# A change to a kernel

A Trainium2 kernel in Tile. Each change is traced through the code before it is run; then its result is given, and at the end why.

## The inputs

From the reference program:

~~~python
D_MODEL = 1024
BATCH = 1
SEQ = 1024
DEPTH = 1
N_META = 16
GRID_W = 64
EPS = 1e-6
MLA_HEADS = 8
MLA_NOPE = 128
MLA_ROPE = 64
MLA_V = 128
MLA_Q_RANK = 256
MLA_KV_RANK = 256
MLA_WIDTH = MLA_HEADS * MLA_V
ROPE_BASE = 10000.0
Q_BLOCK = 128
NA_HEADS = 16
NA_HEAD_DIM = 64
NA_WIDTH = NA_HEADS * NA_HEAD_DIM
NA_WIN_R = 8
NA_WIN_C = 16
D_INNER = MLA_WIDTH + NA_WIDTH
IN_SIZES = (MLA_Q_RANK, MLA_KV_RANK, MLA_ROPE, MLA_WIDTH, NA_WIDTH, NA_WIDTH, NA_WIDTH, NA_WIDTH)
D_IN_PROJ = sum(IN_SIZES)
kernel_name = "hybrid_mla_neighbourhood_attention_encoder_layer"
_drawn_inputs = setup_inputs
def setup_inputs(seed: int = 0) -> dict:
    key = jax.random.key(seed)
    ks = jax.random.split(key, 20)
    f32 = jnp.float32
    def nrm(k, shape, scale):
        return jax.random.normal(k, shape, f32) * scale
    def gain(k, shape):
        return 1.0 + 0.05 * jax.random.normal(k, shape, f32)
    return {
        "x": jax.random.normal(ks[0], (BATCH, SEQ, D_MODEL), f32),
        "meta_tokens": nrm(ks[1], (N_META, D_MODEL), 1.0),
        "norm_w": gain(ks[2], (DEPTH, D_MODEL)),
        "w_in": nrm(ks[3], (DEPTH, D_MODEL, D_IN_PROJ), D_MODEL ** -0.5),
        "q_lat_norm_w": gain(ks[4], (DEPTH, MLA_Q_RANK)),
        "kv_lat_norm_w": gain(ks[5], (DEPTH, MLA_KV_RANK)),
        "w_uq": nrm(ks[6], (DEPTH, MLA_Q_RANK, MLA_HEADS * (MLA_NOPE + MLA_ROPE)), MLA_Q_RANK ** -0.5),
        "w_ukv": nrm(ks[7], (DEPTH, MLA_KV_RANK, MLA_HEADS * (MLA_NOPE + MLA_V)), MLA_KV_RANK ** -0.5),
        "mla_qn_w": gain(ks[8], (DEPTH, MLA_NOPE)),
        "mla_qpe_w": gain(ks[9], (DEPTH, MLA_ROPE)),
        "mla_kn_w": gain(ks[10], (DEPTH, MLA_NOPE)),
        "mla_kpe_w": gain(ks[11], (DEPTH, MLA_ROPE)),
        "na_q_norm_w": gain(ks[12], (DEPTH, NA_HEAD_DIM)),
        "na_k_norm_w": gain(ks[13], (DEPTH, NA_HEAD_DIM)),
        "na_rel_bias": nrm(ks[14], (DEPTH, NA_HEADS, 2 * NA_WIN_R - 1, 2 * NA_WIN_C - 1), 0.5),
        "na_meta_bias": nrm(ks[15], (DEPTH, NA_HEADS, N_META), 0.5),
        "w_out": nrm(ks[16], (DEPTH, D_INNER, D_MODEL), D_INNER ** -0.5),
    }
def setup_inputs(seed=0):
    import zlib
    import numpy as np
    out = dict(_drawn_inputs(seed))
    spreads = {}
    factors = {'norm_w': 7.907,
     'q_lat_norm_w': 8.0,
     'kv_lat_norm_w': 8.0,
     'mla_qn_w': 8.0,
     'mla_qpe_w': 8.0,
     'mla_kn_w': 8.0,
     'mla_kpe_w': 8.0,
     'na_q_norm_w': 8.0,
     'na_k_norm_w': 8.0,
     'na_meta_bias': 5.907}
    for name, (base, spread) in spreads.items():
        noise = np.random.default_rng([zlib.crc32(name.encode()), seed]).standard_normal(out[name].shape)
        drawn = base * np.exp(spread * noise) if base else spread * noise
        out[name] = jnp.asarray(drawn.astype(out[name].dtype))
    for name, factor in factors.items():
        out[name] = (out[name] * factor).astype(out[name].dtype)
    return out
~~~

## The kernel

This version passes the check below. Parts that the changes do not touch are left out, as marked.

~~~python
from contextlib import ExitStack
import numpy as np
import concourse.bass as bass
import concourse.tile as tile
from concourse import mybir
from concourse._compat import with_exitstack
from concourse.masks import make_identity
F32 = mybir.dt.float32
F32R = mybir.dt.float32r
AF = mybir.ActivationFunctionType
ALU = mybir.AluOpType
AX = mybir.AxisListType
PSUM = bass.MemoryType.PSUM
DRAM = bass.MemoryType.DRAM
P = 128
D = 1024
NC = D // P
NT = 8
NM = 16
H = 8
NPAIR = 8
ROWS, COLS = 16, 64
WR, WC = 8, 16
NB = 24
EPS = 1e-6
MASK = 1e30
BIG = 3e38
SCALE = 192.0 ** -0.5
WI = 400
WE = 272
KS = 144
L = 1040
SB = ((0, 348), (348, 346), (694, 346))
def f(ap):
    return ap.bitcast(F32)
def bc(ap, shape):
    return ap.to_broadcast(shape)
@with_exitstack
def hybrid_layer(ctx, tc, x, meta, norm_w, w_na, w_g, w_lat, lat_w, w_uq, w_ukv, vec128, qpe_w, kpe_w,
                 na_w, rel_bias, meta_bias, w_out, c_rope, c_ropem, c_sel, c_rowmask, c_imask, out):
    nc = tc.nc
    ctx.enter_context(tc.manual_schedule(engines={mybir.EngineType.PE}))
    V, S, G, T = nc.vector, nc.scalar, nc.gpsimd, nc.tensor
    const = ctx.enter_context(tc.tile_pool(name="const", bufs=1))
    dram = ctx.enter_context(tc.tile_pool(name="dram", bufs=1, space=DRAM))
    ident = const.tile([P, P], F32, name="ident")
    make_identity(nc, ident)
    mhalf = const.tile([P, 16], F32, name="mhalf")
    G.memset(mhalf, -0.5)
    def load(ap, shape, name, pool=const):
        t = pool.tile(shape, F32, name=name)
        nc.sync.dma_start(t, ap)
        return t
    def load_bc(ap, n, name, pool=const):
        t = pool.tile([P, n], F32, name=name, bufs=1)
        nc.sync.dma_start(t, bass.AP(tensor=ap.tensor, offset=ap.offset, ap=[[0, P], [1, n]]))
        return t
    base_d = dram.tile([16, P, NB * ROWS], F32, name="base_d")
    g_d = dram.tile([16, P, D], F32, name="g_d")
    y_d = dram.tile([16, P, D], F32, name="y_d")
    small = ctx.enter_context(tc.tile_pool(name="small", bufs=5))
    def rstd(ss, n, cnt, np_=P, E=G):
        v = small.tile([P, n], F32, name="rs_v", tag=f"rs_v{n}")[:np_]
        y = small.tile([P, n], F32, name="rs_y", tag=f"rs_y{n}")[:np_]
        t = small.tile([P, n], F32, name="rs_t", tag=f"rs_t{n}")[:np_]
# ... lines 66 to 75 left out
        return y
    def lo_of(dst, src, hi, eng=V):
        eng.tensor_tensor(dst, src, f(hi), op=ALU.subtract)
    def mm(o, l, r, start, stop):
        T.matmul(o, lhsT=l, rhs=r, start=start, stop=stop, skip_group_check=True)
    def tr(o, i):
        T.transpose(out=o, in_=i, identity=ident[: i.shape[0], : i.shape[0]])
    wp = ctx.enter_context(tc.tile_pool(name="wp", bufs=2))
    hctx = ctx.enter_context(ExitStack())
    hp = hctx.enter_context(tc.tile_pool(name="hp", bufs=1))
    pctx = hctx.enter_context(ExitStack())
    psA = pctx.enter_context(tc.tile_pool(name="psA", bufs=2, space=PSUM))
    MW = 32 + NM
    hM = hp.tile([P, NC, MW], F32R, name="hM")
    G.memset(f(hM), 0.0)
    h0ctx = hctx.enter_context(ExitStack())
    hp0 = h0ctx.enter_context(tc.tile_pool(name="hp0", bufs=1))
    hT = [pl.tile([P, NC, 512], F32R, name=f"hT{i}") for i, pl in enumerate((hp0, hp))]
    hTl = [pl.tile([P, NC, 512], F32R, name=f"hTl{i}") for i, pl in enumerate((hp0, hp))]
    def bank(tag):
        t = "st" if tag in ("s", "tr") else tag
        return psA.tile([P, 512], F32, name=f"ps_{tag}", tag=t, bufs=4 if t == "st" else 2)
    def h_of(t, lo):
        if t == NT:
            return hM[:, :, 32:] if lo else hM[:, :, :NM]
        return (hTl if lo else hT)[t // 4][:, :, t % 4 * P:(t % 4 + 1) * P]
    def w_split(src, width, engs=(G, G), dst=None, pool=None, parts=False):
        wf = (pool or wp).tile([P, 2, 384], F32, name="wnf", bufs=1 if pool else 2)[:, :, :width]
        nc.sync.dma_start(wf, src)
        if dst is None:
            wh = wp.tile([P, 2, 384], F32R, name="wnh", bufs=6)[:, :, :width]
            wl = wp.tile([P, 2, 384], F32R, name="wnl", bufs=6)[:, :, :width]
# ... lines 108 to 116 left out
        return wh, wl
    def w_load(src, width, engs=(G, G), parts=False):
        hi, lo = [], []
        for k in range(4):
            wh, wl = w_split(src(k), width, engs, parts=parts)
            hi.append(wh)
            lo.append(wl)
        return (lambda c: hi[c // 2][:, c % 2, :]), (lambda c: lo[c // 2][:, c % 2, :])
    def proj(acc, t, w, s0, s1, c0=0, c1=NC):
        for c in range(c0, c1):
            if t == NT:
                mm(acc[:MW], hM[:, c, :], w[0](c)[:, s0:s1], c == 0, False)
                mm(acc[:NM], hM[:, c, :NM], w[1](c)[:, s0:s1], False, c == NC - 1)
                continue
            for a, b in ((0, 0), (0, 1), (1, 0)):
                mm(acc, h_of(t, a)[:, c, :], w[b](c)[:, s0:s1],
                   c == 0 and a == 0 and b == 0, c == NC - 1 and a == 1)
    def meta_sum(dst, acc):
        S.copy(dst, acc[32:MW])
        V.tensor_tensor(dst, acc[:NM], dst, op=ALU.add)
    gctx = ExitStack()
    gp = gctx.enter_context(tc.tile_pool(name="gp", bufs=2))
    sctx = ExitStack()
    sp = sctx.enter_context(tc.tile_pool(name="setup", bufs=2))
    hn, xs = {}, {}
    def x_load(t):
        n = P if t < NT else NM
        xs[t] = sp.tile([P, D], F32, name="xt", bufs=4)[:n]
        nc.sync.dma_start(xs[t], x[t * P:t * P + n, :] if t < NT else meta)
    def h_norm(t):
        n = P if t < NT else NM
        xt = xs.pop(t)
        sq = sp.tile([P, D], F32, name="sq", bufs=1)[:n]
        ss = small.tile([P, 1], F32, name="ss1")[:n]
        S.activation(sq, xt, AF.Square, accum_out=ss)
        r = rstd(ss, 1, 1.0 / D, n)
        h = sp.tile([P, D], F32, name="h", bufs=3)[:n]
        V.scalar_tensor_tensor(h, xt, r[:, 0:1], nwb[:n], op0=ALU.mult, op1=ALU.mult)
        hn[t] = h
    def h_tr(t):
        n = P if t < NT else NM
        h = hn.pop(t)
        for hf in range(2):
            ps = bank("tr" if hf else "o").rearrange("p (c q) -> p c q", c=4)[:, :, :n]
            for c in range(4):
                tr(ps[:, c, :], h[:, (hf * 4 + c) * P:(hf * 4 + c + 1) * P])
            cs = slice(hf * 4, hf * 4 + 4)
            dh = h_of(t, False)[:, cs, :]
            dl = h_of(t, True)[:, cs, :]
            S.copy(dh, ps)
            lo_of(dl, ps, dh)
    def gate(blk, w, s0, hf):
        acc = bank("acc" if hf else "s")
        ts_ = slice(hf * 512, hf * 512 + 512)
        for c in range(NC):
            mm(acc, w[0](c)[:, s0:s0 + P], hT[hf][:, c, :], c == 0, False)
            mm(acc, w[0](c)[:, s0:s0 + P], hTl[hf][:, c, :], False, False)
            mm(acc, w[1](c)[:, s0:s0 + P], hT[hf][:, c, :], False, c == NC - 1)
        th = gp.tile([P, 512], F32, name="th")
        S.activation(th, acc, AF.Tanh, scale=0.5)
        g2 = gp.tile([P, 512], F32, name="g2")
        V.scalar_tensor_tensor(g2, th, 1.0, acc, op0=ALU.add, op1=ALU.mult)
        nc.sync.dma_start(g_d[blk, :, ts_], g2)
    def g_load(gr, engs=(G, G)):
        w = min(384, 2048 - gr * 384)
        return w_load(lambda k: w_g[:, 2 * k:2 * k + 2, gr * 384:gr * 384 + w], w, engs)
# ... lines 183 to 208 left out
    sp1 = sctx.enter_context(tc.tile_pool(name="setup1", bufs=1))
# ... lines 210 to 212 left out
    selr = sp1.tile([120, ROWS, P], F32R, name="selr")
    S.copy(selr, sel)
    rmask = load(c_rowmask, [P, ROWS], "rmask", sp1)
    rb = sp1.tile([120, 16, NB], F32, name="rb")
# ... lines 217 to 219 left out
    rbh = sp1.tile([120, 16, NB], F32R, name="rbh")
    rbl = sp1.tile([120, 16, NB], F32R, name="rbl")
    S.copy(rbh, rb)
    lo_of(rbl, rb, rbh)
    base = sp1.tile([P, 16, NB, ROWS], F32, name="base")
    def rope_tab(dst, wb, cs, n, nt):
        for k in range(4):
            wi = (0, 1, 1, 0)[k]
            G.tensor_tensor(dst[:n, :nt, k, :], cs[:n, :nt, (0, 0, 2, 1)[k], :],
                            wb[:n, None, wi * 32:wi * 32 + 32].to_broadcast([n, nt, 32]), op=ALU.mult)
    def rope(dst, src, tab, n, nh, pool, E=G):
        tmp = pool.tile([P, nh, 64], F32, name="rope_t", tag=f"rope_t{nh}", bufs=2)[:n]
        tb = lambda k0, k1: tab[:, None, k0:k1, :].to_broadcast([n, nh, k1 - k0, 32])
        v4 = lambda a: a.rearrange("p h (k d) -> p h k d", d=32)
        E.tensor_tensor(v4(tmp)[:, :, 0:1, :], v4(src)[:, :, 1:2, :], tb(2, 3), op=ALU.mult)
        E.tensor_tensor(v4(tmp)[:, :, 1:2, :], v4(src)[:, :, 0:1, :], tb(3, 4), op=ALU.mult)
        E.tensor_tensor(v4(src), v4(src), tb(0, 2), op=ALU.mult)
        two = lambda a: a[:, :, None, :].to_broadcast([n, nh, 2, 64])
        E.tensor_tensor(dst, two(src), two(tmp), op=ALU.add)
    tctx = ctx.enter_context(ExitStack())
    tabp = tctx.enter_context(tc.tile_pool(name="tabp", bufs=1, side="right"))
    tabq = tabp.tile([P, NT, 4, 32], F32, name="tabq")
    tabk = hp.tile([P, NT + 1, 4, 32], F32, name="tabk")
# ... lines 243 to 249 left out
    def bias_rows(rk):
        ps = bank("tr" if rk % 2 else "o")[:, :384].rearrange("p (h b) -> p h b", h=16)
        mm(ps, selr[:, rk, :], rbh, True, False)
        mm(ps, selr[:, rk, :], rbl, False, True)
        V.tensor_scalar(base[:, :, :, rk], ps, -1.0, rmask[:, rk:rk + 1], op0=ALU.mult, op1=ALU.add)
    for gr in range(1, 6):
        gw = g_load(gr)
        for b in range(min(3, 16 - 3 * gr)):
            for hf in range(2):
                gate(3 * gr + b, gw, b * P, hf)
                if gr == 2:
                    for k in range(3):
                        rk = (2 * b + hf) * 3 + k
                        if rk < ROWS:
                            bias_rows(rk)
# ... lines 265 to 269 left out
    np1 = nx.enter_context(tc.tile_pool(name="na1", bufs=1, reuse_waits="tile"))
    np2 = nx.enter_context(tc.tile_pool(name="na2", bufs=2, reuse_waits="tile"))
    imask = load(c_imask, [P, WI], "imask", np1)
    metab = load_bc(meta_bias, 16 * NM, "metab", np1).rearrange("p (h m) -> p h m", h=16)
    V.tensor_scalar(metab, metab, -1.0, None, op0=ALU.mult)
    naw = load(na_w, [P, 2], "naw", np1)
    qkwn = np1.tile([P, 1], F32, name="qkw_na")
    V.scalar_tensor_tensor(qkwn, naw[:, 0:1], -0.125, naw[:, 1:2], op0=ALU.mult, op1=ALU.mult)
    PT = {}
    for j in range(2):
        for k in ("hi", "lo"):
            PT[j, k] = np1.tile([P, 4 * 384], F32R, name=f"PT{j}{k}")
    st = {}
    def na_load(p):
        d = st[p] = {}
        d["w"] = w_load(lambda k: w_na[p, :, 2 * k:2 * k + 2, :], 384, (G, G if p else V), True)
    def na_bias(p):
        d = st[p]
        E = G if p else V
        bs = np2.tile([P, 2, NB * ROWS], F32, name="bs", bufs=1)
        nc.sync.dma_start(bs, base_d[2 * p:2 * p + 2].rearrange("h p n -> p h n"))
        bi = np2.tile([P, 2, WI], F32, name="bi")
        b0 = np2.tile([P, 2, WE], F32, name="b0", bufs=1)
        b7 = np2.tile([P, 2, WE], F32, name="b7", bufs=1)
# ... lines 294 to 298 left out
        for o, bb, w in ((0, 0, 128), (144, 8, 128), (288, 16, 112)):
            E.tensor_tensor(bi[:, :, o:o + w], bs[:, :, bb * 16:bb * 16 + w], im[:, :, o:o + w], op=ALU.add)
        E.memset(bi[:, :, 128:144], MASK)
        E.tensor_copy(bi[:, :, 272:288], mb)
# ... lines 303 to 306 left out
    def v_split(dst, src, n):
        s2 = src.rearrange("p (j d) -> p j d", j=2)
        S.copy(dst[:n, 0:4:3, :], s2)
        lo_of(dst[:n, 1:3, :], s2, dst[:n, 0:4:3, :])
    def na_nat(src, n, width):
        g = width // 64
        sq = np2.tile([P, 256], F32, name="sqn")[:n, :width]
        S.activation(sq, src, AF.Square)
        raw = np2.tile([P, 256], F32, name="raw", bufs=4)[:n, :width]
        S.copy(raw, src)
        ss = small.tile([P, g], F32, name="ssn", tag=f"ssn{g}")[:n]
        V.tensor_reduce(ss, sq.rearrange("p (g d) -> p g d", g=g), axis=AX.X, op=ALU.add)
        r = rstd(ss, g, 1.0 / 64, n)
        r3 = raw.rearrange("p (g d) -> p g d", g=g)
        V.tensor_tensor(r3, r3, r[:, :, None].to_broadcast([n, g, 64]), op=ALU.mult)
        return raw
    def k_split(d, ps, slot, mid=None):
        kM = d["kM"].rearrange("p j (t k) -> p j t k", k=KS)
        a, b = slice(0, 64), slice(64, P)
        for j, h_ in enumerate((a, b)):
            S.copy(slot(kM[h_, j]), ps[h_])
        if mid:
            mid()
        for j, (h_, l_) in enumerate(((a, b), (b, a))):
            lo_of(slot(kM[l_, j]), ps[h_], slot(kM[h_, j]))
    def na_meta(p):
        d = st[p]
        d["kM"] = np2.tile([P, 2, NT * KS], F32R, name="kM")
        d["V"], d["q"], d["nat"] = {}, {}, {}
        acc = bank("acc")
        proj(acc[:, :256], NT, d["w"], 128, 384)
        kv = np2.tile([P, 256], F32, name="sqn")[:NM]
        meta_sum(kv, acc[:, :256])
        Vm = np2.tile([NM, 4, 64], F32R, name="Vm")
        v_split(Vm, kv[:, 128:256], NM)
        d["Vm"] = Vm
        d["natm"] = na_nat(kv[:, :128], NM, 128)
    def na_meta_tr(p):
        d = st[p]
        ps = bank("tr")
        tr(ps[:, :NM], d["natm"])
        k_split(d, ps[:, None, :NM].to_broadcast([P, NT, NM]), lambda a: a[:, :, :NM])
    def na_acc(p, t, acc):
        d = st[p]
        d["nat"][t] = na_nat(acc[:, :256], P, 256)
        vt = np2.tile([P, 4, 64], F32R, name="Vt", bufs=8)
        v_split(vt, acc[:, 256:384], P)
        d["V"][t] = vt
    def na_tr(p, t):
        d = st[p]
        nat = d["nat"].pop(t)
        ps = bank("tr")
        tr(ps[:, :P], nat[:, :P])
        tr(ps[:, P:2 * P], nat[:, P:])
        qh = np2.tile([P, P], F32R, name="qh", bufs=4)
        qs = np2.tile([P, 2, P], F32R, name="qs", bufs=4)
        k_split(d, ps[:, P:2 * P], lambda a: a[:, t, NM:],
                lambda: S.activation(qh, ps[:, :P], AF.Copy, scale=qkwn))
        for j, (l_, h_) in enumerate(((slice(0, 64), slice(64, P)), (slice(64, P), slice(0, 64)))):
            V.scalar_tensor_tensor(qs[l_, j], ps[l_, :P], qkwn[l_], f(qh[l_]), op0=ALU.mult, op1=ALU.subtract)
            G.tensor_copy(qs[h_, j], qh[l_])
        d["q"][t] = qh, qs
    def na_vp(p, t):
        d = st[p]
        vp = np2.tile([P, 4, 64], F32R, name="Vp", bufs=3)
        nc.sync.dma_start(f(vp[:NM]), f(d["Vm"]))
        nc.sync.dma_start(f(vp[NM:]), f(d["V"][t + 1][:112]))
        d["Vp", t] = vp
    def edge(t):
        return t in (0, NT - 1)
    def na_qk(p, t):
        d = st[p]
        w = WE if edge(t) else WI
        k0 = KS * max(t - 1, 0) + NM
        bias = d["b0"] if t == 0 else d["b7"] if t == NT - 1 else d["bi"]
        if t % 4 == 0:
            d["sum", t // 4] = small.tile([P, 4, 2], F32, name="nsum", bufs=2)
        for j in range(2):
            rows = slice(64 * j, 64 * j + 64)
            s_ps = bank("s")[:, :w]
            qh, qs = d["q"][t]
            mm(s_ps, qh[rows], d["kM"][rows, j, k0:k0 + w], True, False)
            mm(s_ps, qs[:, j], d["kM"][:, j, k0:k0 + w], False, True)
            sb = np2.tile([P, WI], F32, name="s_sb", bufs=3)[:, :w]
            mn = small.tile([P, 1], F32, name="nmn")
            V.tensor_tensor_reduce(out=sb, in0=s_ps, in1=bias[:, j, :], scale=1.0, scalar=BIG,
                                   op0=ALU.add, op1=ALU.min, accum_out=mn)
            S.activation(sb, sb, AF.Exp, scale=-1.0, bias=mn, accum_out=d["sum", t // 4][:, t % 4, j:j + 1])
            d["p", j] = sb
    def na_ptr(p, t, j):
        d = st[p]
        base_c = (t % 4) * 384
        sb = d["p", j]
        ps = bank("tr")
        hi, lo = PT[j, "hi"], PT[j, "lo"]
        if not edge(t):
            for n, c in enumerate((0, 272, 144)):
                tr(ps[:, n * P:(n + 1) * P], sb[:, c:c + P])
            parts = ((P, 0, 384),)
        else:
            ms, fs = (0, 1) if t == 0 else (2, 0)
            full = (144, 0) if t == 0 else (0, 144)
            for n, c in enumerate(full):
                tr(ps[:, (fs + n) * P:(fs + n + 1) * P], sb[:, c:c + P])
            tr(ps[:NM, ms * P:(ms + 1) * P], sb[:, 128:144])
            parts = ((P, fs * P, fs * P + 256), (NM, ms * P, ms * P + P))
        for n, c0, c1 in parts:
            S.copy(hi[:n, base_c + c0:base_c + c1], ps[:n, c0:c1])
            lo_of(lo[:n, base_c + c0:base_c + c1], ps[:n, c0:c1], hi[:n, base_c + c0:base_c + c1])
    def na_pv(p, t):
        d = st[p]
        i = t % 4
        hf = t // 4
        base_c = i * 384
        if i == 0:
            d["o"] = [bank("o") for _ in range(2)]
        def pv(j, stat, q0, q1, c0, first=False, k=P):
            sm = stat.rearrange("p (j a) d -> p j (a d)", j=2)
            for w in ("hi", "lo"):
                mm(d["o"][j][:, q0:q1], sm[:k, j, :], PT[j, w][:k, c0:c0 + q1 - q0], first and w == "hi", True)
        for j in range(2):
            q = i * P
            if i > 0:
                pv(j, d["V"][t - 1], q - P, q + P, base_c - P)
            elif t > 0:
                pv(j, d["V"][t - 1], q, q + P, base_c, True)
            if t == 0:
                pv(j, d["Vm"], q, q + P, base_c, True, NM)
                pv(j, d["V"][1], q, q + P, base_c + P)
            elif t < NT - 1:
                pv(j, d["Vp", t], q, q + P, base_c + P)
            else:
                pv(j, d["V"][t], q, q + P, base_c + P)
                pv(j, d["Vm"], q, q + P, base_c + 2 * P, False, NM)
            if i == 3 and t != NT - 1:
                pv(j, d["V"][t], q, q + P, base_c + 2 * P)
        if i == 3:
            y = np2.tile([P, 512], F32, name="y_na", bufs=1)
            for j in range(2):
                a, b = slice(64 * j, 64 * j + 64), slice(64 - 64 * j, 128 - 64 * j)
                S.copy(y[a], d["o"][j][b])
                V.tensor_tensor(y[a], y[a], d["o"][j][a], op=ALU.add)
            d["y"] = y
    def na_sum(p, hf):
        d = st[p]
        gt = np2.tile([P, 512], F32, name="gt")
        nc.sync.dma_start(gt, g_d[8 + p, :, hf * 512:hf * 512 + 512])
        d["gt"] = gt
        r = small.tile([P, 4, 2], F32, name="nr", bufs=2)
        V.reciprocal(r, d["sum", hf])
        rw = np2.tile([P, 4, 2, 64], F32, name="nrw", bufs=1)
        V.tensor_copy(rw, r[:, :, :, None].to_broadcast([P, 4, 2, 64]))
        d["rw"] = rw
    def na_fin(p, hf):
        d = st[p]
        rp = bank("tr")
        for n in range(4):
            tr(rp[:, n * P:(n + 1) * P], d["rw"][:, n].rearrange("p a b -> p (a b)"))
        gt, y = d["gt"], d["y"]
        V.tensor_tensor(gt, gt, rp, op=ALU.mult)
        V.scalar_tensor_tensor(y, y, 0.5, gt, op0=ALU.mult, op1=ALU.mult)
        nc.sync.dma_start(y_d[8 + p, :, hf * 512:hf * 512 + 512], y)
    cnt = const.tile([P, 2], F32, name="cnt")
    G.memset(cnt[:, 0:1], 1.0 / 256)
# ... lines 471 to 473 left out
    def lat_nat(t, acc, q, sq, pieces=None):
        n = P if t < NT else NM
        k = 1 if q else 2
        ss = small.tile([P, 2], F32, name="ssl")[:n, :k]
        if not pieces:
            nat = hp.tile([P, 320], F32, name="natl", bufs=5)[:n]
# ... lines 480 to 482 left out
        S.activation(sq[:n], acc[:, :256], AF.Square, accum_out=ss[:, 0:1])
        if not q:
            S.activation(sq[:n, :64], acc[:, 256:], AF.Square, accum_out=ss[:, 1:2])
        r = rstd(ss, k, 1.0 / 256 if q else cnt[:, :k], n, V)
        if pieces:
            nats[q, t] = pieces
            for k_, pc in enumerate(pieces):
                V.tensor_scalar(pc, acc[:, k_ * P:(k_ + 1) * P], r[:, 0:1], None, op0=ALU.mult)
            return
        V.tensor_scalar(nat[:, :256], acc[:, :256], r[:, 0:1], None, op0=ALU.mult)
        if not q:
            V.tensor_scalar(nat[:, 256:], acc[:, 256:], r[:, 1:2], None, op0=ALU.mult)
            nats["pe", t] = nat[:, 256:]
        nats[q, t] = [nat[:, k_ * P:(k_ + 1) * P] for k_ in range(2)]
    LEAD = 5
    NSTEP = NPAIR * NT
    na_load(0)
    na_bias(0)
    for g in range(-LEAD, NSTEP + 3):
        a, b, pr = g, g - 1, g + LEAD
        on = lambda s: 0 <= s < NSTEP
        part = lambda c0, c1: None
        if on(pr):
            p, t = divmod(pr, NT)
# ... lines 507 to 513 left out
            acc = bank("acc")
            part = lambda c0, c1: proj(acc[:, :384], t, st[p]["w"], 0, 384, c0, c1)
        elif a < NSTEP:
            t = order[pr - NSTEP]
            acc = bank("acc")[:, :320]
            part = lambda c0, c1: proj(acc, t, wk, 0, 320, c0, c1)
        if on(a):
            na_qk(*divmod(a, NT))
        part(0, 5)
        if on(b):
            na_pv(*divmod(b, NT))
        if on(a):
            na_ptr(*divmod(a, NT), 0)
        part(5, 6)
        if on(a):
            na_ptr(*divmod(a, NT), 1)
        part(6, 8)
        if on(pr - 2):
            na_tr(*divmod(pr - 2, NT))
        if on(pr):
            na_acc(p, t, acc)
            if t == 1:
                na_meta_tr(p)
            if t == 7 and p + 1 < NPAIR:
                na_bias(p + 1)
        elif a < NSTEP:
            lat_nat(t, acc, False, np2.tile([P, 256], F32, name="sqn"))
        if on(b - 1) and (b - 1) % 4 == 3:
            na_sum((b - 1) // NT, (b - 1) % NT // 4)
        if on(b - 2) and (b - 2) % 4 == 3:
            na_fin((b - 2) // NT, (b - 2) % NT // 4)
        if on(a + 1) and not edge((a + 1) % NT):
            na_vp(*divmod(a + 1, NT))
    nx.close()
    lctx = ctx.enter_context(ExitStack())
    latp = lctx.enter_context(tc.tile_pool(name="latp", bufs=1, side="right", reuse_waits="tile"))
    mk = lctx.enter_context(tc.tile_pool(name="mk", bufs=2, side="right", reuse_waits="tile"))
    qlT = [latp.tile([P, 2, D], F32R, name=f"qlT{i}") for i in range(2)]
    klT = [latp.tile([P, 2, L], F32R, name=f"klT{i}") for i in range(2)]
    KH = latp.tile([P, L], F32R, name="KH")
    KL = latp.tile([P, L], F32R, name="KL")
    v128 = load(vec128, [P, 2], "v128", latp)
    qkw = latp.tile([P, 1], F32, name="qkw")
    V.tensor_tensor(qkw, v128[:, 0:1], v128[:, 1:2], op=ALU.mult)
    cq = latp.tile([P, 2, 2], F32, name="cq")
    G.memset(cq[:, :, 0:1], 1.0 / 128)
    G.memset(cq[:, :, 1:2], 1.0 / 64)
    MS = 64 + NM
    lw = load(lat_w, [P, 4], "lw", latp)
    st = {}
    def kv_load(h, pool=None):
        st["ukv", h] = w_split(w_ukv[:, h * 256:h * 256 + 256].rearrange("(c p) n -> p c n", p=P), 256, (V, V) if h < 2 else (G, G), None, pool)
    def q_load(hp_, pool=None):
        st["uq", hp_] = w_split(w_uq[:, hp_ * 384:hp_ * 384 + 384].rearrange("(c p) n -> p c n", p=P), 384, (V, V) if hp_ < 1 else (G, G), None, pool)
    def kv_alloc(h):
        st["kT", h] = [mk.tile([P, L], F32R, name=f"mkT{i}") for i in range(2)]
        v = st["V", h] = mk.tile([P, NT + 1, 2, P], F32R, name="mV")
        G.memset(f(v[:MS, NT, 0, :]), 0.0)
    def lat_proj(acc, lT, t, w, n):
        ts_ = slice(t * P, t * P + n)
        for c in range(2):
            mm(acc, lT[0][:, c, ts_], w[0][:, c, :], c == 0, False)
            mm(acc, lT[0][:, c, ts_], w[1][:, c, :], False, False)
            mm(acc, lT[1][:, c, ts_], w[0][:, c, :], False, c == 1)
    def kv_tile(h, t, bank):
        n = P if t < NT else NM
        acc = bank("acc")[:n, :256]
        lat_proj(acc, klT, t, st["ukv", h], n)
        vt = st["V", h][:, t]
        kn = mk.tile([P, P], F32, name="mkn", bufs=6)[:n]
# ... lines 584 to 590 left out
        sq = mk.tile([P, 2 * P], F32, name="msq", bufs=1)[:n, :P]
        ss = small.tile([P, 1], F32, name="mss")[:n]
        S.activation(sq, kn, AF.Square, accum_out=ss)
# ... lines 594 to 596 left out
    def kv_tr(h, ts_, bank):
        ps = bank("tr")
        w = 0
        for t in ts_:
            n = P if t < NT else NM
            tr(ps[:, w:w + n], st.pop(("kn", h, t)))
            w += n
        kc = slice(ts_[0] * P, ts_[0] * P + w)
        kT = st["kT", h]
        S.copy(kT[0][:, kc], ps[:, :w])
        lo_of(kT[1][:, kc], ps[:, :w], kT[0][:, kc])
    def lat_rope(t):
        n = P if t < NT else NM
        kr = mk.tile([P, P], F32, name="kr", tag="mkn", bufs=6)[:n]
        rope(kr.rearrange("p (h k d) -> p h k d", h=1, k=2), nats.pop(("pe", t)).rearrange("p (h d) -> p h d", h=1),
             tabk[:n, t], n, 1, mk, V)
        nats["r", t] = kr
    def lat_tr(t, q, bank):
        n = P if t < NT else NM
        kc = slice(t * P, t * P + n)
        ps = bank("tr").rearrange("p (k n) -> p k n", k=4)[:, :, :n]
        nat = nats.pop((q, t))
        for k in range(2):
            tr(ps[:, k, :], nat[k])
        if not q:
            tr(ps[:, 2, :], nats.pop(("r", t)))
        dst = qlT if q else klT
        w = [lw[:, k + (0 if q else 2):][:, :1] for k in range(2)]
        for k in range(2):
            S.activation(dst[0][:, k, kc], ps[:, k, :], AF.Copy, scale=w[k])
        if not q:
            S.copy(KH[:, kc], ps[:, 2, :])
        for k in range(2):
            V.scalar_tensor_tensor(dst[1][:, k, kc], ps[:, k, :], w[k], f(dst[0][:, k, kc]),
                                   op0=ALU.mult, op1=ALU.subtract)
        if not q:
            lo_of(KL[:, kc], ps[:, 2, :], KH[:, kc])
    def lat_sq():
        return mk.tile([P, 2 * P], F32, name="sql", tag="msq", bufs=1)
# ... lines 636 to 644 left out
        acc = bank("s" if i % 2 else "acc")[:, :320]
# ... lines 646 to 652 left out
    def q_tile(hp_, t, bank, m2, E=G):
        acc = bank("acc")[:, :384]
        lat_proj(acc, qlT, t, st["uq", hp_], P)
        a2 = acc.rearrange("p (h d) -> p h d", h=2)
        raw = m2.tile([P, 2, 192], F32, name="mqraw", bufs=3)
        S.copy(raw, a2)
        sq = m2.tile([P, 384], F32, name="mqsq", bufs=1)
        S.activation(sq, raw.rearrange("p h d -> p (h d)"), AF.Square)
        s2 = sq.rearrange("p (h d) -> p h d", h=2)
        ss = small.tile([P, 2, 2], F32, name="mqss")
        V.tensor_reduce(ss[:, :, 0:1], s2[:, :, :P], axis=AX.X, op=ALU.add)
        V.tensor_reduce(ss[:, :, 1:2], s2[:, :, P:], axis=AX.X, op=ALU.add)
        r = rstd(ss.rearrange("p a b -> p (a b)"), 4, cq.rearrange("p a b -> p (a b)"), P, E)
        r = r.rearrange("p (a b) -> p a b", a=2)
        V.tensor_tensor(raw[:, :, P:], raw[:, :, P:], r[:, :, 1:2].to_broadcast([P, 2, 64]), op=ALU.mult)
        V.tensor_tensor(raw[:, :, :P], raw[:, :, :P], r[:, :, 0:1].to_broadcast([P, 2, P]), op=ALU.mult)
        qr = m2.tile([P, 2, 2, 64], F32, name="mqr", bufs=3)
        rope(qr, raw[:, :, P:], tabq[:, t], P, 2, m2, E)
        st["qn", hp_, t] = raw, qr
    def q_tr(hp_, t, bank):
        raw, qr = st.pop(("qn", hp_, t))
        ps = bank("tr").rearrange("p (k n) -> p k n", k=4)
        for j in range(2):
            tr(ps[:, j, :], raw[:, j, :P])
            tr(ps[:, 2 + j, :], qr[:, j].rearrange("p k d -> p (k d)"))
        qs = mqp.tile([P, 3, 2, P], F32R, name="mq")
        S.activation(qs[:, 0], ps[:, 0:2, :], AF.Copy, scale=qkw)
        S.copy(qs[:, 2], ps[:, 2:4, :])
        V.scalar_tensor_tensor(qs[:, 1], ps[:, 0:2, :], qkw, f(qs[:, 0]), op0=ALU.mult, op1=ALU.subtract)
        lo_of(qs[64:, 2], ps[64:, 2:4, :], qs[64:, 2])
        st["q", hp_, t] = qs
    LQ = 3
    for i in range(NT):
        acc = bank("o" if i % 2 else "s")[:, :256]
        proj(acc, i, wq, 0, 256)
        lat_nat(i, acc, True, lat_sq(), None if i < NT - 2 else
                [mk.tile([P, P], F32, name="natq", tag="mkn", bufs=6) for _ in range(2)])
        if i == 3:
            h0ctx.close()
            mqp = lctx.enter_context(tc.tile_pool(name="mqp", bufs=10, side="right", reuse_waits="tile"))
            lq = hctx.enter_context(tc.tile_pool(name="latq", bufs=1, reuse_waits="tile"))
        for t in ((8, 0), (1, 2), (3, 4), (5,), (6,), (7,), (), ())[i]:
            kv_tile(0, t, bank)
        if i < 2:
            lat_tr(order[NT - 1 + i], False, bank)
        else:
            lat_tr(i - 2, True, bank)
        for ts_ in (((), (0,), (1, 2), (), (3, 4), (5, 6), (), (7, 8))[i],):
            if ts_:
# ... lines 702 to 708 left out
    KO = list(range(8, 16)) + list(range(8))
    PIECES = ((8, 11), (11, 14), (14, 16), (0, 3), (3, 6), (6, 7), (7, 8))
    def y_mq(n=2):
        def one(i):
            c = [mqp.tile([P, 6, P], F32R, name=f"ymq{i}{k}", tag="mq") for k in range(3)]
            return lambda a, b: (c[0][:, a:b] if b <= 6 else c[1][:, a - 6:b - 6] if b <= 8 else
                                 c[2][:, a - 8:b - 8] if b <= 14 else c[1][:, a - 12:b - 12])
        return [one(i) for i in range(n)]
    def y_split(yt, t, piece, stage):
        a, b = piece
        yf = stage()[:, :b - a]
        nc.sync.dma_start(yf, y_d[a:b, :, t * P:(t + 1) * P].rearrange("k p n -> p k n"))
        S.copy(yt[0](a, b), yf)
        lo_of(yt[1](a, b), yf, yt[0](a, b))
    with ExitStack() as mx_:
        m2 = mx_.enter_context(tc.tile_pool(name="m2", bufs=2, reuse_waits="tile"))
        mps = mx_.enter_context(tc.tile_pool(name="mps", bufs=2, space=PSUM, reuse_waits="tile"))
        def mbank(tag):
            t = "st" if tag in ("s", "tr") else tag
            return mps.tile([P, 512], F32, name=f"mps_{tag}", tag=t, bufs={"st": 5, "acc": 2, "o": 1}[t])
        def m_qk(h, t, b):
            j = h % 2
            kT = st["kT", h]
            if b == 0:
                st["sb", h, t] = m2.tile([P, L], F32, name="m_sb", bufs=3)
                st["mx", h, t] = small.tile([P, 3], F32, name="mmx")
            qs = st["q", h // 2, t]
            c0, w = SB[b]
            s_ps = mbank("s")[:, :w]
            ks = slice(c0, c0 + w)
            mm(s_ps, qs[:, 0, j, :], kT[0][:, ks], True, False)
            mm(s_ps, qs[:, 0, j, :], kT[1][:, ks], False, False)
            mm(s_ps, qs[:, 1, j, :], kT[0][:, ks], False, False)
            mm(s_ps, qs[:, 2, j, :], KH[:, ks], False, False)
            mm(s_ps, qs[:, 2, j, :], KL[:, ks], False, True)
            V.tensor_scalar(st["sb", h, t][:, ks], s_ps, -SCALE, BIG, op0=ALU.mult, op1=ALU.min,
                            accum_out=st["mx", h, t][:, b:b + 1])
        def m_exp(h, t):
            sb, mx = st["sb", h, t], st.pop(("mx", h, t))
            if t % 2 == 0:
                st["ms", h, t // 2] = small.tile([P, 2], F32, name="msum", bufs=3)
            nm = small.tile([P, 1], F32, name="mnm")
            V.tensor_reduce(nm, mx, axis=AX.X, op=ALU.min)
            S.activation(sb, sb, AF.Exp, scale=-1.0, bias=nm, accum_out=st["ms", h, t // 2][:, t % 2:t % 2 + 1])
        def m_ptr(h, t, g):
            sb = st["sb", h, t]
            i = t % 2
            if i == 0 and g == 0:
                st["PT", h, t // 2] = [m2.tile([P, NT, 2 * P], F32R, name=f"mPT{k}") for k in range(2)]
            PTt = st["PT", h, t // 2]
            qc = slice(i * P, (i + 1) * P)
            ps = mbank("tr").rearrange("p (k n) -> p k n", k=4)
            for k in range(4):
                tr(ps[:, k, :], sb[:, (4 * g + k) * P:(4 * g + k + 1) * P])
            dh, dl = (PTt[k][:, 4 * g:4 * g + 4, qc] for k in range(2))
            S.copy(dh, ps)
            lo_of(dl, ps, dh)
        def m_ptm(h, blk):
            ps = mbank("tr")[:NM, :2 * P]
            for i in range(2):
                tr(ps[:, i * P:(i + 1) * P], st.pop(("sb", h, 2 * blk + i))[:, D:])
            pm = PM[blk % 2]
            S.copy(pm[:NM], ps)
            lo_of(pm[64:], ps, pm[:NM])
            G.tensor_copy(pm[32:32 + NM], pm[:NM])
        def m_pv(h, blk, k0, k1):
            Vt, PTt = st["V", h], st["PT", h, blk]
            if k0 == 0:
                st["o"] = mbank("o")[:, :256]
            o = st["o"]
            for k in range(k0, k1):
                if k == NT:
                    mm(o, Vt[:MS, k, 0, :], PM[blk % 2], False, True)
                    continue
                for a, b in ((0, 0), (0, 1), (1, 0)):
                    mm(o, Vt[:, k, a, :], PTt[b][:, k, :], k == 0 and a == 0 and b == 0, False)
            if k1 > NT:
                r = small.tile([P, 2], F32, name="mr", bufs=2)
                V.reciprocal(r, st.pop(("ms", h, blk)))
                rp = mbank("tr")[:, :256]
                for n in range(2):
                    tr(rp[:, n * P:(n + 1) * P], r[:, n:n + 1].to_broadcast([P, P]))
                qc = slice(blk * 256, blk * 256 + 256)
                gt = m2.tile([P, 256], F32, name="mgt")
                nc.sync.dma_start(gt, g_d[h, :, qc])
                V.tensor_tensor(gt, gt, rp, op=ALU.mult)
                V.scalar_tensor_tensor(gt, o, 0.5, gt, op0=ALU.mult, op1=ALU.mult)
                nc.sync.dma_start(y_d[h, :, qc], gt)
        lat_tr(NT - 2, True, mbank)
        q_tile(0, LQ, mbank, m2, V)
        pend = [([], []), ([], [(0, LQ)])]
        PM = [m2.tile([MS, 2 * P], F32R, name=f"PM{k}", bufs=1) for k in range(2)]
        for k in range(2):
            G.memset(f(PM[k]), 0.0)
        NS = H * NT
        wo, yT = {}, {}
        y_pieces = {-5: ((0, 0), (0, 1)), -4: ((0, 2), (0, 3)), -3: ((0, 4), (0, 5)), -2: ((1, 0), (1, 1)),
                    -1: ((1, 2), (1, 3), (0, 6)), 0: ((1, 4), (1, 5), (1, 6))}
        for s in range(NS + 3):
            cur = s < NS
            h, t = divmod(s, NT)
            if cur and t == 2 and h + 2 < H:
                kv_load(h + 2)
                if h % 2 == 0:
                    q_load(h // 2 + 1)
            if cur and t == 0:
                if h + 1 < H:
                    kv_alloc(h + 1)
            kv_now, q_now = [], []
            if NS - 10 <= s < NS - 3:
                i = s - (NS - 10)
                k = KO[i]
                wo[k] = [[], []]
                for n in range(2):
                    dst = None
# ... lines 824 to 826 left out
                    src = w_out[k * P:(k + 1) * P, n * 512:n * 512 + 512].rearrange("p (c n) -> p c n", c=2)
                    for ab, v in enumerate(w_split(src, 256, (G, G), dst)):
                        wo[k][ab].append(v)
            if s == NS - 5:
                vt = mk.tile([P, NT + 1, 2, P], F32R, name="y0h", tag="mV").rearrange("p k a n -> p (k a) n")
                kt = [mk.tile([P, L], F32R, name=f"y0l{i}", tag=f"mkT{i}")[:, :D].rearrange("p (k n) -> p k n", n=P)
                      for i in range(2)]
                yT[0] = [lambda a, b: vt[:, a:b], lambda a, b: kt[a // 8][:, a % 8:a % 8 + b - a]]
                yT[1] = y_mq()
            for t_, pc in y_pieces.get(s - NS, ()):
                y_split(yT[t_], t_, PIECES[pc], lambda: m2.tile([P, 3, P], F32, name="yf", tag="mqraw", bufs=3))
            if cur and h + 1 < H:
                kv_now = [(h + 1, k) for k in ((), (), (0, 1), (2, 3), (4, 5), (6, 7, 8), (), ())[t]]
                if h % 2:
                    q_now = [(h // 2 + 1, t)]
            if s + LQ + 1 < NT:
                q_now = [(0, s + LQ + 1)]
            prev = divmod(s - 1, NT) if 0 <= s - 1 < NS else None
            pend_kv, pend_q = pend.pop(0)
            kvl = list(kv_now)
            for b in range(3):
                if cur:
                    m_qk(h, t, b)
                if kvl:
                    kv_tile(*kvl.pop(0), mbank)
                if b == 0 and pend_kv:
                    kv_tr(pend_kv[0][0], [t_ for _, t_ in pend_kv], mbank)
            if cur:
                m_exp(h, t)
            if s == 0:
                lat_tr(NT - 1, True, mbank)
            if prev:
                m_ptr(*prev, 0)
            odd = s % 2 == 1
            blk = (s - 3) // 2 if odd else (s - 4) // 2
            if 0 <= blk < NS // 2:
                m_pv(*divmod(blk, NT // 2), *((0, 5) if odd else (5, 9)))
            if prev:
                m_ptr(*prev, 1)
            for x_ in q_now:
                q_tile(*x_, mbank, m2, G if x_[0] else V)
            for x_ in pend_q:
                q_tr(*x_, mbank)
            if not odd and 0 <= s - 2 < NS:
                m_ptm(*divmod((s - 2) // 2, NT // 2))
            pend.append((kv_now, q_now))
    with ExitStack() as ox:
        o1 = ox.enter_context(tc.tile_pool(name="o1", bufs=1, reuse_waits="tile"))
        o2 = ox.enter_context(tc.tile_pool(name="o2", bufs=2, reuse_waits="tile"))
        ops = ox.enter_context(tc.tile_pool(name="ops", bufs=8, space=PSUM, reuse_waits="tile"))
        def y_load(t):
            if t % 2:
                yT[t] = y_mq()
            else:
                yo = o2.tile([P, 16, P], F32R, name="yo", bufs=1)
                yT[t] = [lambda a, b: yo[:, a:b], y_mq(1)[0]]
            for pc in ((8, 11), (11, 14), (14, 16), (0, 3), (3, 6), (6, 8)):
                y_split(yT[t], t, pc, lambda: o2.tile([P, 3, P], F32, name="yfo"))
        def out_mm(t, k, ns=(0, 1)):
            for a, b in ((0, 0), (0, 1), (1, 0)):
                for n in ns:
                    mm(accs[t][n], yT[t][a](k, k + 1)[:, 0], wo[k][b][n],
                       k == KO[0] and a == 0 and b == 0, k == KO[-1] and a == 1)
        def out_start(t):
            accs[t] = [ops.tile([P, 512], F32, name="oacc") for _ in range(2)]
        def out_end(t, ns=(0, 1)):
            for n in ns:
                c = slice(n * 512, n * 512 + 512)
                xo = o2.tile([P, 512], F32, name="xo")
                nc.sync.dma_start(xo, x[t * P:(t + 1) * P, c])
                V.tensor_tensor(xo, accs[t][n], xo, op=ALU.add)
                nc.sync.dma_start(out[t * P:(t + 1) * P, c], xo)
        for i, k in enumerate(KO[7:]):
            if i == 0:
                a, b = KH[:, :D], KL[:, :D]
            elif i == 1:
                a, b = (mk.tile([P, L], F32R, name=f"wok{j}", tag=f"mkT{j}")[:, :D] for j in range(2))
            elif i == 2:
                v = mk.tile([P, NT + 1, 2, P], F32R, name="wov", tag="mV").rearrange("p k a n -> p (k a n)")
                a, b = v[:, :D], v[:, D:2 * D]
            else:
                a = o1.tile([P, D], F32R, name=f"woh{k}")
                b = o1.tile([P, D], F32R, name=f"wol{k}")
            halves = lambda w: [w[:, n * 512:n * 512 + 512] for n in range(2)]
            wo[k] = [halves(a), halves(b)]
            for n in range(2):
                wf = wp.tile([P, 2, 384], F32, name="wnf", bufs=2).rearrange("p a b -> p (a b)")[:, :512]
                nc.sync.dma_start(wf, w_out[k * P:(k + 1) * P, n * 512:n * 512 + 512])
                S.copy(wo[k][0][n], wf)
                lo_of(wo[k][1][n], wf, wo[k][0][n], V)
        accs = {}
        out_start(0)
        out_start(1)
        for k in KO:
            out_mm(0, k)
            out_mm(1, k)
            if k == KO[6]:
                y_load(2)
        out_end(0)
        out_end(1)
        for t in range(2, NT - 1):
            out_start(t)
            y_load(t + 1)
            for k in KO:
                out_mm(t, k)
            out_end(t)
        t = NT - 1
        out_start(t)
        for n in range(2):
            for k in KO:
                out_mm(t, k, (n,))
            out_end(t, (n,))
    lctx.close()
    tctx.close()
def _tables():
# ... lines 942 to 962 left out
    c_rowmask = np.ascontiguousarray(np.tile(rowmask, (8, 1)))
# ... lines 964 to 973 left out
def _layout(a):
# ... lines 975 to 979 left out
    r = dict(
# ... lines 981 to 986 left out
        na_w=np.tile(np.stack([a["na_q_norm_w"][0], a["na_k_norm_w"][0]], axis=1), (2, 1)),
# ... lines 988 to 991 left out
_BACC = dict(dynamic_dma_scratch_size=1024)
_ORDER = ["x", "meta", "norm_w", "w_na", "w_g", "w_lat", "lat_w", "w_uq", "w_ukv", "vec128", "qpe_w", "kpe_w",
          "na_w", "rel_bias", "meta_bias", "w_out", "c_rope", "c_ropem", "c_sel", "c_rowmask", "c_imask"]
def kernel(**inputs):
# ... lines 996 to 1000 left out
    for name in _ORDER:
        a = host[name]
        arrays[f"in_{name}_dram"] = a
        args.append(nc.dram_tensor(f"in_{name}_dram", a.shape, mybir.dt.from_np(a.dtype), kind="ExternalInput").ap())
    args.append(nc.dram_tensor("out_0_dram", (ROWS * COLS, D), F32, kind="ExternalOutput").ap())
# ... lines 1006 to 1011 left out
~~~

## The check

Each version is built for the chip and then run in the instruction-level simulator with its race detector on. The run must end, and the outputs must be finite and agree with the reference within bounds. A version can fail by a data race, a semaphore race, a deadlock, NaN or inf, wrong values, a read of memory that it has not written, or a refusal by the build. The simulator fills memory that was never written with NaN and refuses most reads of bytes that still belong to an earlier tile. Tile gives a tile its slot at its first write; tiles of one tag take their slots in the order in which the code first writes them, while other ready work may be reordered; a deadlock over slots is found when the kernel is built.

## Change 1, to the kernel above

~~~diff
--- before.py
+++ after.py
@@ -275,10 +275,6 @@
     naw = load(na_w, [P, 2], "naw", np1)
     qkwn = np1.tile([P, 1], F32, name="qkw_na")
     V.scalar_tensor_tensor(qkwn, naw[:, 0:1], -0.125, naw[:, 1:2], op0=ALU.mult, op1=ALU.mult)
-    PT = {}
-    for j in range(2):
-        for k in ("hi", "lo"):
-            PT[j, k] = np1.tile([P, 4 * 384], F32R, name=f"PT{j}{k}")
     st = {}
     def na_load(p):
         d = st[p] = {}
@@ -395,58 +391,45 @@
             d["p", j] = sb
     def na_ptr(p, t, j):
         d = st[p]
-        base_c = (t % 4) * 384
         sb = d["p", j]
-        ps = bank("tr")
-        hi, lo = PT[j, "hi"], PT[j, "lo"]
+        ps = bank("tr")[:, :384].rearrange("p (c n) -> p c n", c=3)
+        pt = d["PT", j] = np2.tile([P, 3, 2, P], F32R, name=f"PT{j}")
         if not edge(t):
             for n, c in enumerate((0, 272, 144)):
-                tr(ps[:, n * P:(n + 1) * P], sb[:, c:c + P])
-            parts = ((P, 0, 384),)
+                tr(ps[:, n, :], sb[:, c:c + P])
+            parts = ((P, 0, 3),)
         else:
-            ms, fs = (0, 1) if t == 0 else (2, 0)
-            full = (144, 0) if t == 0 else (0, 144)
-            for n, c in enumerate(full):
-                tr(ps[:, (fs + n) * P:(fs + n + 1) * P], sb[:, c:c + P])
-            tr(ps[:NM, ms * P:(ms + 1) * P], sb[:, 128:144])
-            parts = ((P, fs * P, fs * P + 256), (NM, ms * P, ms * P + P))
+            for n, c in enumerate((144, 0) if t == 0 else (0, 144)):
+                tr(ps[:, n, :], sb[:, c:c + P])
+            tr(ps[:NM, 2, :], sb[:, 128:144])
+            parts = ((P, 0, 2), (NM, 2, 3))
         for n, c0, c1 in parts:
-            S.copy(hi[:n, base_c + c0:base_c + c1], ps[:n, c0:c1])
-            lo_of(lo[:n, base_c + c0:base_c + c1], ps[:n, c0:c1], hi[:n, base_c + c0:base_c + c1])
+            S.copy(pt[:n, c0:c1, 0, :], ps[:n, c0:c1])
+        for n, c0, c1 in parts:
+            lo_of(pt[:n, c0:c1, 1, :], ps[:n, c0:c1], pt[:n, c0:c1, 0, :])
     def na_pv(p, t):
         d = st[p]
-        i = t % 4
-        hf = t // 4
-        base_c = i * 384
+        i = t % 2
         if i == 0:
-            d["o"] = [bank("o") for _ in range(2)]
-        def pv(j, stat, q0, q1, c0, first=False, k=P):
-            sm = stat.rearrange("p (j a) d -> p j (a d)", j=2)
-            for w in ("hi", "lo"):
-                mm(d["o"][j][:, q0:q1], sm[:k, j, :], PT[j, w][:k, c0:c0 + q1 - q0], first and w == "hi", True)
+            d["o"] = [bank("o").rearrange("p (t n) -> p t n", t=2) for _ in range(2)]
+        if edge(t):
+            vs = ((d["V"][1 if t == 0 else t - 1], P), (d["V"][t], P), (d["Vm"], NM))
+        else:
+            vs = ((d["V"][t - 1], P), (d["Vp", t], P), (d["V"][t], P))
         for j in range(2):
-            q = i * P
-            if i > 0:
-                pv(j, d["V"][t - 1], q - P, q + P, base_c - P)
-            elif t > 0:
-                pv(j, d["V"][t - 1], q, q + P, base_c, True)
-            if t == 0:
-                pv(j, d["Vm"], q, q + P, base_c, True, NM)
-                pv(j, d["V"][1], q, q + P, base_c + P)
-            elif t < NT - 1:
-                pv(j, d["Vp", t], q, q + P, base_c + P)
-            else:
-                pv(j, d["V"][t], q, q + P, base_c + P)
-                pv(j, d["Vm"], q, q + P, base_c + 2 * P, False, NM)
-            if i == 3 and t != NT - 1:
-                pv(j, d["V"][t], q, q + P, base_c + 2 * P)
-        if i == 3:
-            y = np2.tile([P, 512], F32, name="y_na", bufs=1)
+            for n, (v, k) in enumerate(vs):
+                sm = v.rearrange("p (j a) d -> p j (a d)", j=2)
+                mm(d["o"][j][:, i, :], sm[:k, j, :], d["PT", j][:k, n].rearrange("p a n -> p (a n)"), n == 0, n == 2)
+        if i == 1:
+            u = np2.tile([P, 2, 2, P], F32, name="u_na", bufs=1)
             for j in range(2):
                 a, b = slice(64 * j, 64 * j + 64), slice(64 - 64 * j, 128 - 64 * j)
-                S.copy(y[a], d["o"][j][b])
-                V.tensor_tensor(y[a], y[a], d["o"][j][a], op=ALU.add)
-            d["y"] = y
+                o = d["o"][j].rearrange("p t (a n) -> p t a n", a=2)
+                S.copy(u[a], o[b])
+                V.tensor_tensor(u[a], u[a], o[a], op=ALU.add)
+            if t % 4 == 1:
+                d["y"] = np2.tile([P, 4, P], F32, name="y_na", bufs=1)
+            V.tensor_tensor(d["y"][:, t % 4 - 1:t % 4 + 1], u[:, :, 0, :], u[:, :, 1, :], op=ALU.add)
     def na_sum(p, hf):
         d = st[p]
         gt = np2.tile([P, 512], F32, name="gt")
@@ -462,7 +445,7 @@
         rp = bank("tr")
         for n in range(4):
             tr(rp[:, n * P:(n + 1) * P], d["rw"][:, n].rearrange("p a b -> p (a b)"))
-        gt, y = d["gt"], d["y"]
+        gt, y = d["gt"], d["y"].rearrange("p t n -> p (t n)")
         V.tensor_tensor(gt, gt, rp, op=ALU.mult)
         V.scalar_tensor_tensor(y, y, 0.5, gt, op0=ALU.mult, op1=ALU.mult)
         nc.sync.dma_start(y_d[8 + p, :, hf * 512:hf * 512 + 512], y)
@@ -722,7 +705,7 @@
         lo_of(yt[1](a, b), yf, yt[0](a, b))
     with ExitStack() as mx_:
         m2 = mx_.enter_context(tc.tile_pool(name="m2", bufs=2, reuse_waits="tile"))
-        mps = mx_.enter_context(tc.tile_pool(name="mps", bufs=2, space=PSUM, reuse_waits="tile"))
+        mps = ctx.enter_context(tc.tile_pool(name="mps", bufs=2, space=PSUM, reuse_waits="tile"))
         def mbank(tag):
             t = "st" if tag in ("s", "tr") else tag
             return mps.tile([P, 512], F32, name=f"mps_{tag}", tag=t, bufs={"st": 5, "acc": 2, "o": 1}[t])
@@ -797,11 +780,20 @@
         lat_tr(NT - 2, True, mbank)
         q_tile(0, LQ, mbank, m2, V)
         pend = [([], []), ([], [(0, LQ)])]
+        accs, wo, yT = {}, {}, {}
+        def out_mm(t, k, ns=(0, 1)):
+            for a, b in ((0, 0), (0, 1), (1, 0)):
+                for n in ns:
+                    mm(accs[t][n], yT[t][a](k, k + 1)[:, 0], wo[k][b][n],
+                       k == KO[0] and a == 0 and b == 0, k == KO[-1] and a == 1)
+        def out_start(t):
+            accs[t] = [mbank("st" if t % 2 else "acc") for _ in range(2)]
         PM = [m2.tile([MS, 2 * P], F32R, name=f"PM{k}", bufs=1) for k in range(2)]
         for k in range(2):
             G.memset(f(PM[k]), 0.0)
         NS = H * NT
-        wo, yT = {}, {}
+        FILL = {-1: (0,), 0: (1, 2), 1: (3,), 2: (4,)}
+        NF = 5
         y_pieces = {-5: ((0, 0), (0, 1)), -4: ((0, 2), (0, 3)), -3: ((0, 4), (0, 5)), -2: ((1, 0), (1, 1)),
                     -1: ((1, 2), (1, 3), (0, 6)), 0: ((1, 4), (1, 5), (1, 6))}
         for s in range(NS + 3):
@@ -869,11 +861,14 @@
                 q_tr(*x_, mbank)
             if not odd and 0 <= s - 2 < NS:
                 m_ptm(*divmod((s - 2) // 2, NT // 2))
+            if s == NS - 1:
+                out_start(0)
+            for k in FILL.get(s - NS, ()):
+                out_mm(0, KO[k])
             pend.append((kv_now, q_now))
     with ExitStack() as ox:
         o1 = ox.enter_context(tc.tile_pool(name="o1", bufs=1, reuse_waits="tile"))
         o2 = ox.enter_context(tc.tile_pool(name="o2", bufs=2, reuse_waits="tile"))
-        ops = ox.enter_context(tc.tile_pool(name="ops", bufs=8, space=PSUM, reuse_waits="tile"))
         def y_load(t):
             if t % 2:
                 yT[t] = y_mq()
@@ -882,13 +877,6 @@
                 yT[t] = [lambda a, b: yo[:, a:b], y_mq(1)[0]]
             for pc in ((8, 11), (11, 14), (14, 16), (0, 3), (3, 6), (6, 8)):
                 y_split(yT[t], t, pc, lambda: o2.tile([P, 3, P], F32, name="yfo"))
-        def out_mm(t, k, ns=(0, 1)):
-            for a, b in ((0, 0), (0, 1), (1, 0)):
-                for n in ns:
-                    mm(accs[t][n], yT[t][a](k, k + 1)[:, 0], wo[k][b][n],
-                       k == KO[0] and a == 0 and b == 0, k == KO[-1] and a == 1)
-        def out_start(t):
-            accs[t] = [ops.tile([P, 512], F32, name="oacc") for _ in range(2)]
         def out_end(t, ns=(0, 1)):
             for n in ns:
                 c = slice(n * 512, n * 512 + 512)
@@ -914,11 +902,10 @@
                 nc.sync.dma_start(wf, w_out[k * P:(k + 1) * P, n * 512:n * 512 + 512])
                 S.copy(wo[k][0][n], wf)
                 lo_of(wo[k][1][n], wf, wo[k][0][n], V)
-        accs = {}
-        out_start(0)
         out_start(1)
         for k in KO:
-            out_mm(0, k)
+            if k not in KO[:NF]:
+                out_mm(0, k)
             out_mm(1, k)
             if k == KO[6]:
                 y_load(2)
~~~

### Trace

1. Hunks in order.
 - `np1` loses the four persistent `PT` tiles of `[P, 1536]`.
 - `na_ptr`: a PT tile per (t, j), `[P, 3, 2, P]`, tags `PT0`/`PT1` in `np2` (bufs 2). Index 2 is hi/lo, index 1 the key chunk.
 - `na_pv`: works in pairs of query tiles (`i = t % 2`). The two `o` banks are viewed as (t, n); there is a new scratch `u_na`; `y_na` is allocated at `t % 4 == 1` instead of `i == 3`.
 - `na_fin`: takes `d["y"]` through a rearrange.
 - `mps` is entered on `ctx`; `accs`, `out_mm` and `out_start` move into the MLA block.
 - `FILL` starts part of output tile 0 early. The `ops` pool goes, so output accumulators use tags `acc` and `st`.

2. Do the chunks meet the right V? For a middle t, `k0 = KS*(t-1)+NM` and width 400. Columns 0:128 are tile t-1, 144:272 tile t, 272:400 the 16 metas plus 112 keys of t+1. The transposes take `(0, 272, 144)` and `vs` is V[t-1], Vp[t], V[t]. At t=0 the chunks are 144, 0, 128:144 against V[1], V[0], Vm; at t=7 they are 0, 144, 128:144 against V[6], V[7], Vm. All three agree.

3. Shapes: `d["PT", j][:k, n]` is [k, 2, 128], flattened to 256 moving columns; `sm[:k, j, :]` is 128 stationary columns; the output `d["o"][j][:, i, :]` is [128, 256], half a bank. At an edge, chunk 2 has only 16 written rows, and `k = NM` reads only those.

4. Accumulation bits: `n == 0` sets start, which, as the Trainium skill's PSUM page states, clears the bits of the whole bank but no data. With i=0 the group of three matmuls finishes before i=1's start clears the bits, and columns 0:256 are not accumulated into again. PE program order holds the groups apart, so the data of i=0 survives until evacuation.

5. PT slot life: `na_pv(b)` runs with b = g-1 before `na_ptr(a, 0)` and `na_ptr(a, 1)` of the same g. So `d["PT", j]` in `st[p]` is still tile b's when pv reads it. At g=3, pv(2) reads the tile made at g=2, then ptr(3) takes the slot of t=1, whose reader pv(1) ran at g=2. The name and the slot are both sound here.

6. Evacuation at odd t: `S.copy(u[a], o[b])` moves 64 rows across halves, then `u[a] + o[a]` has one PSUM and one SBUF input. The sum of `u[:, :, 0, :]` and `u[:, :, 1, :]` adds the hi and lo parts. Target columns are `t % 4 - 1:t % 4 + 1`: 0:2 for t=1 and 5, 2:4 for t=3 and 7. Two writes fill one `y_na`.

7. Is `d["y"]` still the right tile when `na_fin` reads it? The loop calls `na_fin((b - 2) // NT, (b - 2) % NT // 4)` when `(b - 2) % 4 == 3`, that is at b = 5, 9, 13, and so on. In the same iteration, earlier in the text, `na_pv(*divmod(b, NT))` runs.
 - g=2, b=1: `t % 4 == 1`, y tile A is allocated, columns 0:2 written.
 - g=4, b=3: columns 2:4 of A written. A now holds half 0.
 - g=5, b=4: `na_sum(0, 0)` sets `gt` and `rw`.
 - g=6, b=5: `na_pv(0, 5)` has `i == 1` and `t % 4 == 1`, so `d["y"] = np2.tile(...)` rebinds the key to tile B and writes B's columns 0:2. Later in the same iteration `na_fin(0, 0)` fetches `d["y"]`.
 Both calls use `st[0]`, so `na_fin(0, 0)` gets B, not A.

8. What does that read touch? `V.scalar_tensor_tensor(y, y, 0.5, gt, ...)` reads all 512 columns of B. Only 0:256 have been written, by t=4 and 5. Columns 256:512 of B get their first pv write at b=7, two iterations later. With `bufs=1` B sits in A's slot, so those bytes were last written by A's t=3 add. A has no reader left, so it is released after its second write and B may take the slot. The read therefore hits bytes of an earlier tile that B never wrote, which the simulator refuses. Tile's reordering cannot mend it, because the operand is bound by the Python name. The write at b=7 stands later in the program than the read, so it is ordered behind it.

9. In the original, y was allocated at i=3, and the next one at b=7, after `na_fin` at b=5. The move from `i == 3` to `t % 4 == 1` is what brings the allocation ahead of the reader.

10. Does the second half share it? At b=9, `na_pv(1, 1)` sets `st[1]["y"]`, while `na_fin(0, 1)` reads `st[0]["y"]`, still B. The name is right there. The new tile's first write must wait for B's release, which follows `na_fin(0, 1)`. Only PE is manually scheduled; the rp transposes need no y, and the `o` banks are freed by the `u` reads, which precede the y add. VectorE's ready `na_fin` work may go ahead, so no cycle shows in the printed lines.

11. Output side: out_start(0) takes tag `acc` (2 banks) at s=63, where h=7 gives no `kv_now` or `q_now`. `FILL` uses KO[0..4] = 8..12 at s = 63..66. `wo[8..12]` are made at s = 54..58, and pieces (8, 11) and (11, 14) of yT[0] at s=59. The later loop skips `KO[:NF]`, exactly these five. Tile 1 takes two of the five `st` banks; banks sum to 5+2+1 = 8. The names `accs`, `wo` and `yT`, used from the `ox` block, are defined before it.

12. Space: PT falls from 24576 bytes to 2*2*3072 = 12288 per partition, and `u_na` adds 2048, so the total shrinks. No build refusal shows.

13. Weighing: one fault stands, certain on every schedule and met at the first `na_fin` of pair 0. `na_fin(0, 0)` reads the new `y_na`, half of it unwritten and holding the old tile's data. Wrong values would follow if the read were let through, but the read itself comes first. The forecast is a refused read of bytes not written in their tile.

Verdict before the run: it reads memory that it has not written, or goes out of bounds (chance of passing: 3 in 100).

### Result

The version read memory that it had not written, or went out of bounds.

~~~text
RuntimeError: Attempt to read data for sbuf tensor y_na_2751 (id: 443) accessed memory that's potentially conflicting with
  - y_na_2253 (line 431, id: 347)
~~~

## Trying a fix

Steps 7 to 9 already found this. `y_na_2751` fits tile B, the new `y_na` from `na_pv(0, 5)`, which `na_fin(0, 0)` reads; `y_na_2253` fits tile A, and line 431 is its allocation under `t % 4 == 1`. A possible repair is a name per half, and a second slot lets both halves live.

~~~diff
--- before.py
+++ after.py
@@ -429,6 +429,6 @@
                 V.tensor_tensor(u[a], u[a], o[a], op=ALU.add)
             if t % 4 == 1:
-                d["y"] = np2.tile([P, 4, P], F32, name="y_na", bufs=1)
-            V.tensor_tensor(d["y"][:, t % 4 - 1:t % 4 + 1], u[:, :, 0, :], u[:, :, 1, :], op=ALU.add)
+                d["y", t // 4] = np2.tile([P, 4, P], F32, name="y_na", bufs=2)
+            V.tensor_tensor(d["y", t // 4][:, t % 4 - 1:t % 4 + 1], u[:, :, 0, :], u[:, :, 1, :], op=ALU.add)
     def na_sum(p, hf):
         d = st[p]
@@ -446,5 +446,5 @@
         for n in range(4):
             tr(rp[:, n * P:(n + 1) * P], d["rw"][:, n].rearrange("p a b -> p (a b)"))
-        gt, y = d["gt"], d["y"].rearrange("p t n -> p (t n)")
+        gt, y = d["gt"], d["y", hf].rearrange("p t n -> p (t n)")
         V.tensor_tensor(gt, gt, rp, op=ALU.mult)
         V.scalar_tensor_tensor(y, y, 0.5, gt, op0=ALU.mult, op1=ALU.mult)
~~~

`na_fin(0, 0)` now reads A, whose four query tiles are all written. B takes the other slot, so its write at b=5 need not wait for the store of A. The second slot costs 2048 bytes per partition, against 10240 that the change saved. The main risk is a fault the stopped run never reached, in the early output matmuls or the PSUM pool that now outlives its block. The counts in step 11 speak against one, so a pass is likely. Chance of passing: 88 in 100.

The patched version passed the check.

The run confirms the name per half: the build, the race detector and the values pass, the early output matmuls included; the patched version was not run on a chip. The patch cures the fault and gives up 2048 bytes per partition but no part of the change. `bufs=2` also spares tile B's first write a wait for A's release; no run tested the new key with one slot, so that the second is needed is not proven. The printed lines show no other place to mend.

## Why change 1 failed

The deciding rule is the check's: the simulator refuses most reads of bytes that still belong to an earlier tile, and it refused this one. A dictionary key holds the tile bound last in the order in which the Python code runs, so Tile's reordering cannot bring the older one back.

What protected these lines was the allocation at `i == 3`, at b = 3 and 7, either side of the reader at b = 5.

By the code a chip would be harmed: half 0 of `y_d[8 + p]` would receive query tiles 4 and 5 in the columns of tiles 0 and 1, and `na_fin(p, 1)` would scale tiles 4 and 5 again. Not run.

The trace in hindsight. Step 7 decided it, by running b = 1 to 5 and noting that `na_pv` stands before `na_fin` in one iteration; step 8 turned the rebinding into a read of columns that the new tile had not written. Both hold.

Recounted and right: readers at b = 5, 9, 13; PT storage from 24576 to 12288 bytes; `u_na` 2048 bytes; `wo[8..12]` at s = 54 to 58; banks 5+2+1 = 8.

The refusal came from the simulator, so the build, where a deadlock over slots is found, had passed with one slot for `y_na`: step 10's forecast of no cycle stands for the failing version. That run ended at the read, so it says nothing on the values of the early output matmuls of step 11. The patched version keeps those matmuls and their banks, so its pass bears step 11 out.

To carry over. When a change moves a tile's allocation or its reader in a software-pipelined loop and a delayed stage fetches the tile through a dictionary key, list the iterations that bind the key and those that read it, including statement order within one iteration.
